# A change to a kernel

A Trainium2 kernel in raw Bass. Each change is traced through the code before it is run; then its result is given, and at the end why.

## The inputs

From the reference program:

~~~python
D_MODEL = 1024
BATCH = 1
SEQ = 512
DEPTH = 2
HEAD_DIM = 64
GM_GROUPS = 4
GM_CHUNK = 128
GM_WIDTH = GM_GROUPS * HEAD_DIM
DA_HEADS = 4
DA_QK_DIM = HEAD_DIM // 2
DA_V_DIM = HEAD_DIM
DA_QK_WIDTH = DA_HEADS * 2 * DA_QK_DIM
DA_WIDTH = DA_HEADS * DA_V_DIM
NSA_HEADS = 8
NSA_KV_GROUPS = 2
NSA_WIDTH = NSA_HEADS * HEAD_DIM
NSA_KV_WIDTH = NSA_KV_GROUPS * HEAD_DIM
CMP_LEN = 32
CMP_STRIDE = 16
CMP_HIDDEN = 256
SLC_LEN = 64
SLC_TOPK = 16
WIN = 512
FORCE_BONUS = 1000.0
Q_BLOCK = 128
SLC_Q_BLOCK = 64
D_FF = 2816
ROPE_THETA = 10000.0
EPS = 1e-6
N_MOD = 9
D_MIX = GM_WIDTH + DA_WIDTH + NSA_WIDTH
IN_WIDTHS = (GM_WIDTH, GM_WIDTH,
             DA_QK_WIDTH, DA_QK_WIDTH, DA_WIDTH,
             NSA_WIDTH, NSA_KV_WIDTH, NSA_KV_WIDTH, NSA_KV_WIDTH,
             NSA_KV_WIDTH, NSA_KV_WIDTH, NSA_KV_WIDTH, 3 * NSA_HEADS)
D_IN = 2 * GM_WIDTH + 2 * DA_QK_WIDTH + DA_WIDTH + NSA_WIDTH + 6 * NSA_KV_WIDTH + 3 * NSA_HEADS
DEPTH_2 = 1
D_MIX_2 = D_MODEL
def setup_inputs(seed=0):
    out = dict(first_inputs(seed))
    for name, value in second_inputs(seed + 1).items():
        if name != "x":
            out[name + "_2"] = value
    return out
def setup_inputs(seed=0):
    import zlib
    import numpy as np
    out = dict(_drawn_inputs(seed))
    spreads = {}
    factors = {'gm_ln_g': 5.217, 'da_lambda': 8.0, 'da_sub_g': 4.984, 'nsa_cmp_pe': 28.253}
    for name, (base, spread) in spreads.items():
        noise = np.random.default_rng([zlib.crc32(name.encode()), seed]).standard_normal(out[name].shape)
        drawn = base * np.exp(spread * noise) if base else spread * noise
        out[name] = __import__('jax').numpy.asarray(drawn.astype(out[name].dtype))
    for name, factor in factors.items():
        out[name] = (out[name] * factor).astype(out[name].dtype)
    return out
~~~

## The kernel

This version passes the check below. Parts that the changes do not touch are left out, as marked.

~~~python
import math
from contextlib import ExitStack
import numpy as np
import concourse.bass as bass
from concourse import mybir
F32 = mybir.dt.float32
U32 = mybir.dt.uint32
F32R = mybir.dt.float32r
BF16 = mybir.dt.bfloat16
ALU = mybir.AluOpType
ACT = mybir.ActivationFunctionType
X = mybir.AxisListType.X
P = 128
D = 1024
S = 512
L = 2
KD = D // P
TT = S // P
FF = 2816
KF = FF // P
HD = 64
NC = (S - 32) // 16 + 1
EPS = 1e-6
LN_EPS = 1e-5
# ... lines 25 to 27 left out
TOP = 16
# ... lines 29 to 35 left out
P_BADA, P_NG, P_LNG, P_BS, P_SUBG, P_LAMV, P_PE, P_ALL = 0, 72, 96, 352, 608, 609, 737, 784
Q_CAW, Q_CAB, Q_NG, Q_NB, Q_PSC, Q_CCW, Q_L1G, Q_L1B, Q_FG, Q_ALL = 0, 62, 64, 66, 68, 70, 76, 84, 92, 112
GU, DQ, DK, NQ, KC, VC, KS, KW, NZ = 0, 2, 4, 6, 10, 12, 14, 15, 16
TG, TD, TVS, TVW, TGT, NTOK = 0, 256, 512, 640, 768, 792
class Chain:
# ... lines 41 to 45 left out
    def add(self, ins):
        ins.then_inc(self.sem, 1)
        self.n += 1
    def wait(self):
        self.eng.wait_ge(self.sem, self.base + self.n)
        if self.passed is not None:
            self.eng.sem_inc(self.passed, 1)
# ... lines 53 to 58 left out
    def leave(self, turns):
        assert self.n == self.per, (self.n, self.per)
        self.base, self.n = 0, self.outer + turns * self.per
def semaphores(nc, ctx, names, stage):
    sems = {}
    for n in names.split():
        n, _, many = n.partition("*")
        own = [ctx.enter_context(nc.semaphore(f"{stage}_{n}{k}" if many else f"{stage}_{n}")) for k in range(int(many or 1))]
        sems[n] = own if many else own[0]
    return sems
def zero(sp, sems):
    for own in sems.values():
        for s in own if isinstance(own, list) else [own]:
            sp.sem_clear(s)
class Handover:
    def __init__(self):
        self.before, self.now = None, None
    def take(self, nc, stage, names):
        ctx = ExitStack()
        self.now = (ctx, semaphores(nc, ctx, names, stage))
        return self.now[1]
# ... lines 80 to 82 left out
    def leave(self):
        if self.before is not None:
            self.before[0].close()
        self.before = self.now
def modulate(nc, T, link, n):
    c = slice(24 * n, 24 * n + 16)
    link(nc.vector.tensor_tensor(T.mod[:, c], T.raw[:, c], T.par[:, P_BADA + 24 * n:P_BADA + 24 * n + 16], ALU.add))
    link(nc.vector.scalar_tensor_tensor(T.gain[:, 8 * n:8 * n + 8], T.mod[:, 24 * n + 8:24 * n + 16], 1.0,
                                        T.par[:, P_NG + 8 * n:P_NG + 8 * n + 8], ALU.add, ALU.mult))
def modulate_gate(nc, T, link, n):
    c = slice(24 * n + 16, 24 * n + 24)
    link(nc.vector.tensor_tensor(T.mod[:, c], T.raw[:, c], T.par[:, P_BADA + 24 * n + 16:P_BADA + 24 * n + 24], ALU.add))
    if n != 1:
        link(nc.vector.tensor_scalar(T.mod[:, c], T.mod[:, c], 0.5, None, ALU.mult))
# ... lines 97 to 183 stand in the diff
    def __init__(self, nc, T, M, first):
        self.nc, self.T, self.M, self.first = nc, T, M, first
    def ahead(self, sp=None, act=None, pool=None, pe=None):
        if sp is not None:
            for j in range(2):
                sp.sem_inc(self.M["w_in"][j], 32)
        if act is not None:
            act.sem_inc(self.M["w_hi"], 3)
        if pool is not None:
            pool.sem_inc(self.M["w_lo"], 5)
        if pe is not None:
            pe.sem_inc(self.M["w_mm"], 4)
    def load(self, sp, i, j):
        sp.wait_ge(self.M["w_lo"], i * 4 + j + 1)
        sp.dma_start(self.T.wraw[:, j % 2], self.T.d["wts"][self.first + i * 4 + j]).then_inc(self.M["w_in"][j % 2], 16)
    def landed(self, sp, n):
        sp.wait_ge(self.M["w_in"][n % 2], 16 * (n // 2) + 16)
    def round(self, act, i, j):
        act.wait_ge(self.M["w_in"][j % 2], i * 32 + 16 * (j // 2) + 16)
        act.wait_ge(self.M["w_mm"], i * 4 + j + 1)
        self.nc.scalar.activation(self.T.whi[:, j % 4], self.T.wraw[:, j % 2], ACT.Copy).then_inc(self.M["w_hi"], 1)
    def rest(self, pool, i, j):
        pool.wait_ge(self.M["w_hi"], i * 4 + j + 1)
        self.nc.gpsimd.tensor_tensor(self.T.wlo[:, j % 4], self.T.wraw[:, j % 2], self.T.whi[:, j % 4].bitcast(F32),
                                     ALU.subtract).then_inc(self.M["w_lo"], 1)
# ... lines 209 to 214 left out
    def slices(self, pe, i, j, out, xh, xl, k0, kt, first, last, x_split):
        pe.wait_ge(self.M["w_lo"], i * 4 + j + 3)
# ... lines 217 to 221 left out
        mm.then_inc(self.M["w_mm"], 1)
    def times(self, pe, i, j, out, xh, xl):
        self.slices(pe, i, j, out, [xh[:, k] for k in range(KD)], [xl[:, k] for k in range(KD)], 0, KD, True, True, None)
    def pair(self, pe, out, xh, xl, x_hi, x_lo, n=0, done=0, order=range(KD)):
        pe.wait_ge(self.M["w_lo"], n + 4)
        for at, k in enumerate(order):
# ... lines 228 to 238 left out
def keep_busy(nc, T, pe, out, n, width=S):
    for _ in range(n):
        nc.tensor.matmul(out[:, 0:width], T.const[:, C_IDENT:C_IDENT + P], T.const[:, 0:width], start=True, stop=True,
                         skip_group_check=True)
HALVES = (slice(0, S // 2), slice(S // 2, S))
class Sums:
    def __init__(self, nc, T, M, acc, sq, ps):
        self.nc, self.T, self.M, self.acc, self.sq, self.ps = nc, T, M, acc, sq, ps
# ... lines 247 to 257 left out
    def add(self, pool, o):
        pool.wait_ge(self.M["n_sq"], o + 1)
        if o >= 2:
            pool.wait_ge(self.M["n_acc"], o - 1)
        self.nc.gpsimd.tensor_tensor(self.acc, self.acc, self.sq[:, o % 2], ALU.add).then_inc(self.M["n_acc"], 1)
# ... lines 263 to 269 left out
    def root(self, act):
# ... lines 271 to 275 left out
    def spread(self, pe):
        spread(self.nc, self.T, pe, self.M["n_rstd"], self.T.psN)
def token_sums(nc, T, out, x, first, last, tiles=range(TT)):
    for t in tiles:
        mm = nc.tensor.matmul(out[:, t:t + 1], x[:, t * P:(t + 1) * P], T.const[:, C_ONES:C_ONES + 1],
                              start=first and t == 0, stop=last and t == TT - 1, skip_group_check=True)
    return mm
def widen(nc, T, dve, sem):
    nc.vector.reciprocal(T.inv[:, :], T.root[:, :]).then_inc(sem, 1)
    dve.wait_ge(sem, 1)
    wide = T.wide[:, :].rearrange("p (t m) -> p t m", t=TT)
    for a in range(2):
        nc.vector.tensor_copy(wide[:, 2 * a:2 * a + 2], T.inv[:, 2 * a:2 * a + 2].unsqueeze(2).to_broadcast([P, 2, P])
                              ).then_inc(sem, 1)
def spread(nc, T, pe, sem, out):
    for t in range(TT):
        pe.wait_ge(sem, t // 2 + 2)
        mm = nc.tensor.matmul(out[:, t * P:(t + 1) * P], T.wide[:, t * P:(t + 1) * P], T.const[:, C_IDENT:C_IDENT + P],
                              start=True, stop=True, skip_group_check=True)
    return mm
N_SEMS = "n_u n_hi n_lo "
def norm_split(nc, T, M, u, hi, lo, gain, shift, act=None, dve=None):
    slots = u.shape[1]
    for k in range(KD + 1):
        if act is not None and k < KD:
            act.wait_ge(M["n_u"], k + 1)
            nc.scalar.activation(hi[:, k], u[:, k % slots], ACT.Identity, bias=shift[:, k:k + 1]).then_inc(M["n_hi"], 1)
        if dve is not None:
            if k < KD:
                if slots == 2 and k >= 2:
                    dve.wait_ge(M["n_lo"], k - 1)
                nc.vector.scalar_tensor_tensor(u[:, k % slots], T.xT[:, k], gain[:, k:k + 1], T.psN[:, :],
                                               ALU.mult, ALU.mult).then_inc(M["n_u"], 1)
            if k:
                dve.wait_ge(M["n_hi"], k)
                nc.vector.scalar_tensor_tensor(lo[:, k - 1], u[:, (k - 1) % slots], shift[:, k - 1:k],
                                               hi[:, k - 1].bitcast(F32), ALU.add,
                                               ALU.subtract).then_inc(M["n_lo"], 1)
def split(nc, M, x, hi, lo, dve):
    for k in range(KD):
        dve.wait_ge(M["x_hi"], k + 1)
        nc.vector.tensor_tensor(lo[:, k], x[:, k], hi[:, k].bitcast(F32), ALU.subtract).then_inc(M["x_lo"], 1)
FFN_T, PROJ_T, OUT_T = 2 * KF + 3 * KD, NZ, KD
FFN_SEMS = (N_SEMS + S_SEMS + Q_SEMS + "f_silu f_prod f_ahi f_act f_res f_par f_ch f_lam f_exp f_pre "
# ... lines 320 to 325 stand in the diff
    UP = 2 * KF
    PIECES = ((0, 8), (8, 7), (15, 7))
    EARLY = 0 if which else 7
    ahead = which and layer + 1 < L
    col0, dots = (0, 16 * ahead) if which else (16 + 4 * EARLY, 56 - 4 * EARLY)
    mod_layer = layer + which
# ... lines 332 to 339 stand in the diff
            ahe = c2.enter_context(nc.sbuf_tensor("f_ahe" + T.tag + str(which), [P, KF - KL, S], F32R))
            ale = c2.enter_context(nc.sbuf_tensor("f_ale" + T.tag + str(which), [P, KF - KL, S], F32R))
# ... lines 342 to 347 stand in the diff
        a32 = sb("f_a32", [P, 2, S])
        lt = sb("f_lt", [P, 16])
        some = sb("m_some", [P, 48])
        with ExitStack() as c2:
            hh = c2.enter_context(nc.sbuf_tensor("f_hh" + T.tag + str(which), [P, KD, S], F32R))
            hl = c2.enter_context(nc.sbuf_tensor("f_hl" + T.tag + str(which), [P, KD, S], F32R))
        wrow = sb("m_wrow", [P, 3, 2, D])
# ... lines 355 to 360 stand in the diff
        with nc.Block() as block:
            @block.sync
# ... lines 363 to 377 stand in the diff
                if ahead:
                    sp.dma_start(T.par[:, :], T.d["par"][layer + 1]).then_inc(M["f_par"], 16)
                for n in range(UP, UP + 3):
                    W.load(sp, n // 4, n % 4)
                rows = 0
                for o in range(KD):
                    while rows < dots // 2 and 2 * rows < sum(split[:o + 1]):
                        if rows < 3:
                            sp.wait_ge(M["w_mm"], UP + 4)
                        else:
                            sp.wait_ge(M["m_dot"], 4 * EARLY + 2 * (rows - 3) + 3)
                        sp.dma_start(wrow[:, rows % 3], T.d["ada"][mod_layer, col0 // 2 + rows]
                                     ).then_inc(M["m_row"][rows % 3], 16)
                        rows += 1
                    for n in range(UP + 3 + 3 * o, min(UP + 6 + 3 * o, FFN_T + 4)):
                        W.load(sp, n // 4, n % 4)
                W.load(sp, (FFN_T + 3) // 4, 3)
                for n in (2, 3):
                    W.landed(sp, FFN_T + n)
# ... lines 397 to 403 stand in the diff
                for o in range(KD):
                    for n in range(UP + 3 + 3 * o, UP + 6 + 3 * o):
                        W.rest(pool, n // 4, n % 4)
                    if 1 <= o < KD - 1:
                        Q.add(pool, o)
# ... lines 409 to 426 stand in the diff
                nc.scalar.activation(lt[:, 3:4], T.eps[:, 0:1], ACT.Sqrt).then_inc(M["f_pre"], 1)
                for o in range(KD):
                    for n in range(UP + 3 + 3 * o, UP + 6 + 3 * o):
                        W.round(act, n // 4, n % 4)
                    Q.square(act, o, M["f_res"])
                Q.root(act)
# ... lines 433 to 441 stand in the diff
                        pe.wait_ge(M["f_prod"], i * 2 + j // 2 + 1)
                        W.times(pe, i, j, ps[:, j], hh, hl)
                for o in range(KD):
                    if o >= 2:
                        pe.wait_ge(M["f_res"], o - 1)
                    for c, (k0, kt) in enumerate(PIECES):
# ... lines 448 to 450 left out
                        W.slices(pe, n // 4, n % 4, psD[:, o % 2], hi, lo, k0, kt, c == 0, c == 2,
                                 M["f_act"] if o == 0 else None)
                Q.total(pe, psD[:, 0])
                keep_busy(nc, T, pe, psD[:, 0], 4, P)
                Q.spread(pe)
# ... lines 456 to 462 stand in the diff
                    dve.wait_ge(M["w_mm"], i * 4 + 2 * g + 6)
                    nc.vector.tensor_tensor(a32[:, g], sg[:, g], ps[:, 2 * g + 1], ALU.mult).then_inc(M["f_prod"], 1)
                    dve.wait_ge(M["f_prod"], i * 2 + g + 3)
                    nc.vector.tensor_copy(hi, a32[:, g]).then_inc(M["f_ahi"], 1)
                    dve.wait_ge(M["f_ahi"], i * 2 + g + 1)
                    nc.vector.tensor_tensor(lo, a32[:, g], hi.bitcast(F32), ALU.subtract).then_inc(M["f_act"], 1)
                if EARLY:
                    with dve.Fori(0, EARLY) as i:
                        for g in range(2):
                            gated(i, g, ah[:, i * 2 + g], al[:, i * 2 + g])
                            dve.wait_ge(M["m_early"][g], i * 16 + 16)
# ... lines 474 to 476 left out
                        dve.wait_ge(M["m_dot"], i * 4 + 5)
                        nc.vector.tensor_copy(T.raw[:, bass.ds(i * 4 + 16, 4)], some[:, 0:4]).then_inc(M["m_raw"], 1)
# ... lines 479 to 496 left out
                for o in range(KD):
                    for _ in range(split[o]):
                        j = d // 2
                        dve.wait_ge(M["m_row"][j % 3], 16 * (j // 3) + 16)
# ... lines 501 to 527 left out
def proj_mix(nc, T, layer):
    with ExitStack() as ctx:
        M = T.sems.take(nc, "proj_mix", N_SEMS + S_SEMS + "p_rope p_wt p_hi p_lo p_tmm p_tout z_act z_dve "
                                "r_w r_rot r_t1 r_rope r_ch r_var r_root r_tri r_vn r_gelu r_sq r_sg r_y r_sig "
                                "c_w1 c_pe c_zero c_mm1 c_silu c_turn c_hid c_mm2 c_k c_rot")
        sb = lambda n, s, t=F32: ctx.enter_context(nc.sbuf_tensor(n + T.tag, s, t))
        hh = sb("p_hh", [P, KD, S], F32R)
        hl = sb("p_hl", [P, KD, S], F32R)
# ... lines 536 to 552 left out
        W = Stream(nc, T, M, layer * LAYER_T + FFN_T)
# ... lines 554 to 561 left out
        shift = T.mod[:, 24:32]
        norm = (nc, T, M, h, hh, hl, T.gain[:, 8:16], shift)
# ... lines 564 to 569 left out
        with nc.Block() as block:
# ... lines 571 to 591 left out
            def _(pool):
                W.ahead(pool=pool)
                def blocks(kv):
                    made = 8 * kv
                    for g in range(2):
                        pool.wait_ge(M["z_dve"], 2 * kv + g + 1)
                        src = T.z[:, (KC, VC)[kv] + g, :].rearrange("p (c l two) -> p l c two", two=2, l=8)
# ... lines 599 to 626 left out
            def _(act):
# ... lines 628 to 641 left out
                for s in range(ROPE0 + 1, PROJ_T + 1):
                    z = Z_ORDER[s - 1]
                    act.wait_ge(M["w_mm"], s + 4)
                    if z >= DQ:
                        scale = 32 ** -0.5 if DQ <= z < DK else 64 ** -0.5 if NQ <= z < NQ + 4 else 1.0
# ... lines 647 to 849 left out
def soft_attention(nc, T):
# ... lines 851 to 855 left out
    SLOTS, LAG = 4, 3
# ... lines 857 to 870 left out
    with ExitStack() as ctx:
        M = T.sems.take(nc, "soft_attention", "a_s a_nm a_e a_rc a_pr a_ch a_t a_te a_td a_pv a_o "
                                "a_cs a_cm a_ce a_cp a_ct a_cte a_gate b_sq b_sum b_mean b_root b_wide b_mm b_y")
# ... lines 874 to 883 left out
        sq = sb("a_sq", [P, 2, S])
        root = sb("a_root", [P, 16])
# ... lines 886 to 899 left out
            def _(sp):
                T.sems.zero_before(sp)
# ... lines 902 to 1050 left out
            def _(pool):
                def weigh(g):
                    _, t, i, s = place(g)
                    n = P * (i + 1)
                    q = g % SLOTS
                    at = TGT + 3 * t + 1 + s
                    pool.wait_ge(M["a_rc"], g - G0 + 1)
                    for h in range(2):
                        nc.gpsimd.tensor_scalar(pb[:, q, h, 0:n], pb[:, q, h, 0:n], rc[:, q, h:h + 1],
                                                T.tok[:, i, at + 12 * h:at + 12 * h + 1], ALU.mult,
                                                ALU.mult).then_inc(M["a_pr"], 1)
                for g in range(G0, G):
                    weigh(g)
# ... lines 1064 to 1172 left out
        M = T.sems.take(nc, "out_proj", S_SEMS + Q_SEMS + "x_hi x_lo o_res o_pre")
# ... lines 1174 to 1176 left out
        sq = ctx.enter_context(nc.sbuf_tensor("o_sq" + T.tag, [P, 2, S], F32))
        pre = ctx.enter_context(nc.sbuf_tensor("o_pre" + T.tag, [P, 16], F32))
        W = Stream(nc, T, M, at)
        ps = ctx.enter_context(nc.psum_tensor("o_ps" + T.tag, [P, 4, S], F32))
# ... lines 1181 to 1183 left out
            def _(sp):
                T.sems.zero_before(sp)
                W.ahead(sp=sp)
                for n in range(4, OUT_T + 4):
                    W.load(sp, n // 4, n % 4)
                for n in (2, 3):
                    W.landed(sp, OUT_T + n)
            @block.scalar
            def _(act):
                W.ahead(act=act)
                for k in range(KD):
                    nc.scalar.activation(yh[:, k], T.y[:, k], ACT.Copy).then_inc(M["x_hi"], 1)
                W.round(act, 0, 3)
                nc.scalar.activation(pre[:, 0:1], T.eps[:, 0:1], ACT.Sqrt).then_inc(M["o_pre"], 1)
                for o in range(KD):
                    n = o + 4
                    if n < OUT_T + 3:
                        W.round(act, n // 4, n % 4)
                    Q.square(act, o, M["o_res"])
                Q.root(act)
            @block.gpsimd
            def _(pool):
                W.ahead(pool=pool)
                W.rest(pool, 0, 3)
                for o in range(KD):
                    n = o + 4
                    if n < OUT_T + 3:
                        W.rest(pool, n // 4, n % 4)
                    if 1 <= o < KD - 1:
                        Q.add(pool, o)
            @block.tensor
            def _(pe):
                W.ahead(pe=pe)
                keep_busy(nc, T, pe, ps[:, 3], 1)
                W.pair(pe, ps, yh, yl, M["x_hi"], M["x_lo"])
                for n in range(2, OUT_T):
                    if n >= 4:
                        pe.wait_ge(M["o_res"], n - 3)
                    W.times(pe, n // 4, n % 4, ps[:, n % 4], yh, yl)
                Q.total(pe, ps[:, 0])
                keep_busy(nc, T, pe, ps[:, 0], 4, P)
                Q.spread(pe)
            @block.vector
            def _(dve):
                split(nc, M, T.y, yh, yl, dve)
                for o in range(KD):
                    dve.wait_ge(M["w_mm"], o + 5)
                    for t in (slice(0, S),) if o < KD - 1 else HALVES:
                        xt = T.xT[:, o, t]
                        nc.vector.scalar_tensor_tensor(xt, ps[:, o % 4, t], T.mod[:, o + 40:o + 41], xt, ALU.mult,
                                                       ALU.add).then_inc(M["o_res"], 1)
                Q.rstd(dve)
# ... lines 1236 to 1239 left out
def second_mix(nc, T):
# ... lines 1241 to 1243 left out
    PADA, PADP, PADC = 32, 16, 2
# ... lines 1245 to 1247 left out
    scale = HD ** -0.5
# ... lines 1249 to 1259 left out
        M = T.sems.take(nc, "second_mix", S_SEMS + "x_f x_hi x_lo p_wt v_tmm z_act z_dve "
                                "v_w v_pad v_diag v_ch v_conv v_dmm v_dc v_win v_pool v_mu v_cen v_sq v_var v_root v_rcp "
                                "v_nrm v_sc v_y k_c k_s k_sig k_scan k_w k_t k_te k_pv k_o "
                                "o_first o_piv o_low o_res n_acc n_sqa l_part l_mu l_msb l_cen l_cp l_sq l_sum l_var l_pre l_root n_rstd")
# ... lines 1264 to 1270 left out
        sg = sb("m_sg", [P, 2, S])
        chs = sb("m_chs", [P, 2, S])
        stay = sb("k_stay", [P, 2, sum(widths)])
        take = sb("k_take", [P, 2, sum(widths)])
# ... lines 1275 to 1282 left out
        first = sb("v_first", [P, 2, 16])
# ... lines 1284 to 1289 left out
        psD = T.psN
# ... lines 1291 to 1294 left out
        q1 = T.q1
        W = Stream(nc, T, M, L * LAYER_T)
# ... lines 1297 to 1301 left out
        def bank(name):
            return psZ[:, uses.index(name) % 2]
# ... lines 1304 to 1311 left out
            def _(sp):
                T.sems.zero_before(sp)
                W.ahead(sp=sp)
                sp.dma_start(pw[:, :, :], T.d["pw"]).then_inc(M["v_w"], 16)
                for n in range(4, 8):
                    W.load(sp, n // 4, n % 4)
                sp.dma_start(wt[:, :, :], T.d["wtok2"]).then_inc(M["p_wt"], 16)
                for n in range(8, MIX_T + 4):
                    W.load(sp, n // 4, n % 4)
                for n in (2, 3):
                    W.landed(sp, MIX_T + n)
# ... lines 1323 to 1549 left out
                def add(out, src, a, by):
                    nc.gpsimd.tensor_tensor(out[:, a, PADP:], src[:, a, PADP:], src[:, a, PADP - by:PADP + S - by],
                                            ALU.add).then_inc(M["v_win"], 1)
# ... lines 1553 to 1732 left out
def flat(tile, row, size, at=0):
    whole = tile[:, :, :].rearrange("p m k -> p (m k)")
    at = row * tile.shape[-1] + at
# ... lines 1736 to 1825 left out
        src = self.T.d["wts"][self.first + n].rearrange("p (a b) -> p a b", a=self.raw(n).shape[1])
# ... lines 1827 to 1831 left out
    def round(self, act, n):
        if n in AHEAD:
            act.wait_ge(self.M["w_ahead"][n - AHEAD[0]], 16)
        else:
            apart = sum(1 for a in AHEAD if a < n and a % 2 == n % 2)
            act.wait_ge(self.M["w_in"][n % 2], 16 * (n // 2 - apart) + 16)
        act.wait_ge(self.M["w_mm"], n + 1 if n < 6 else n + 3)
        hi = self.T.whi[:, self.at(n)].rearrange("p (a b) -> p a b", a=self.raw(n).shape[1])
        self.nc.scalar.activation(hi, self.raw(n), ACT.Copy).then_inc(self.M["w_hi"], 1)
    def rest(self, pool, n):
        pool.wait_ge(self.M["w_hi"], n + 1)
        hi = self.T.whi[:, self.at(n)].rearrange("p (a b) -> p a b", a=self.raw(n).shape[1])
        lo = self.T.wlo[:, self.at(n)].rearrange("p (a b) -> p a b", a=self.raw(n).shape[1])
        self.nc.gpsimd.tensor_tensor(lo, self.raw(n), hi.bitcast(F32), ALU.subtract).then_inc(self.M["w_lo"], 1)
# ... lines 1846 to 1852 left out
def peer(nc, T):
    NQ2 = 2 * PH
    GROUPS = TT * PH
    FIRST, PAIR, FOUR = 96, 2, 4
    LOW, TOPS, SPARE, OWN = 5, 4, 2, SLOTS_OWN
    PARTS = ((0, 4), (4, 4), (4, 8), (8, 8))
    STEP0, PER = 5, len(PARTS)
    ROWS = PAIR * PER
# ... lines 1861 to 1869 left out
    with ExitStack() as ctx:
        M = T.sems.take(nc, "peer", S_SEMS + f"w_ahead*5 x_t x_n x_hi x_lo e_keys e_q e_q0 e_s0 e_s1 e_sc e_sv e_top e_ch e_x e_xo x_c x_cp g_uv*{LOW + TOPS + OWN + SPARE} "
                                "g_dot g_gelu g_w g_diag g_mm g_ln g_wide g_lnp g_al g_ch g_st g_cp g_rt g_fin g_out g_end h_dif h_exp h_pick h_some")
        W = Queries(nc, T, M, L * LAYER_T + MIX_T)
        B, xtok = T.B, T.xtok
        xh, xl, keys, q, scores_kept = T.xh, T.xl, T.keys, T.q, T.kept
        dot, wgt, diag, aid = T.dot, T.wgt, T.diag, T.aid
        rest, st, mv = T.rest, T.st, T.mv
# ... lines 1878 to 1886 left out
        early = [own0 + i for i in range(OWN)] + [2, 4] + [spare0 + i for i in range(SPARE)]
        EARLY = len(early)
# ... lines 1889 to 1894 left out
        earlier = []
# ... lines 1896 to 1906 left out
        with nc.Block() as block:
# ... lines 1908 to 1959 left out
            def _(pe):
# ... lines 1961 to 1989 left out
                def widen(a):
                    pe.wait_ge(M["g_ln"], 16)
                    pe.wait_ge(M["e_q"], NQ2)
                    if a:
                        pe.wait_ge(M["e_sv"], NQ2)
                        pe.wait_ge(M["e_top"], NQ2)
                    for k in range(4):
                        one = T.const[0:8, C_IDENT + 4 * a + k:C_IDENT + 4 * a + k + 1].to_broadcast([8, P])
                        mm = nc.tensor.matmul((psQ, psS)[a][:, k // 2, k % 2 * 256:k % 2 * 256 + 256], one, lnrow, start=True,
                                              stop=True)
                    mm.then_inc(M["g_wide"], 1)
# ... lines 2001 to 2070 left out
            def _(act):
# ... lines 2072 to 2090 left out
                def weights(s):
# ... lines 2092 to 2097 left out
                    for k in range(size):
                        at = j0 % TOP + k
                        nc.scalar.activation(wgt[:, s % 4, k:k + 1], dot[:, s % 4, k:k + 1], ACT.Copy,
                                             scale=T.gates[:, j0 // TOP, at:at + 1]).then_inc(M["g_w"], 1)
# ... lines 2102 to 2104 left out
                    for k in range(size):
                        nc.scalar.activation(diag[:, s % 4, k], ident, ACT.Copy,
                                             scale=wgt[:, s % 4, k:k + 1]).then_inc(M["g_diag"], 1)
                for k in range(KD):
                    act.wait_ge(M["x_t"], k + 1)
                    nc.scalar.activation(T.xT[:, k], tmp[:, k % 2], ACT.Identity,
                                         scale=T.q1[:, Q_L1G + k:Q_L1G + k + 1],
                                         bias=T.q1[:, Q_L1B + k:Q_L1B + k + 1]).then_inc(M["x_n"], 1)
# ... lines 2113 to 2180 left out
            def _(dve):
# ... lines 2182 to 2202 left out
                def kept(u):
                    src, tv, ti = rest[:, 1], B["best"], B["pos"]
# ... lines 2205 to 2353 left out
def build(nc, d):
    T = Tensors()
    T.d = d
    T.sems = Handover()
    with ExitStack() as ctx:
        sb = lambda n, s: ctx.enter_context(nc.sbuf_tensor(n, s, F32))
        T.const = sb("const", [P, C_ALL])
        T.xT = sb("xT", [P, KD, S])
        T.q1 = sb("q1", [P, Q_ALL])
        T.eps = sb("eps", [P, 16])
        T.zero = sb("zero", [P, P])
        with ExitStack() as cw:
            T.wraw = cw.enter_context(nc.sbuf_tensor("wraw", [P, 2, D], F32))
            T.whi = cw.enter_context(nc.sbuf_tensor("whi", [P, 4, D], F32R))
            T.wlo = cw.enter_context(nc.sbuf_tensor("wlo", [P, 4, D], F32R))
# ... lines 2369 to 2371 left out
            T.psN = ctx.enter_context(nc.psum_tensor("psN", [P, S], F32))
# ... lines 2373 to 2407 left out
        T.low = sb("g_low", [P, 5, 2 * D])
        sb("g_hold", [P, 2 * S + TT * D + 4096 + SLOTS_OWN * 2 * D + 2048 + 2048 + 1024 + 3072 + 256 + 128 + small])
        T.top = sb("g_top", [P, 4, 2 * D])
        peer(nc, T)
def first_block(nc, T):
    with ExitStack() as c1:
        s1 = lambda n, s: c1.enter_context(nc.sbuf_tensor(n, s, F32))
        T.crow = s1("crow", [P, D])
        T.par = s1("par", [P, P_ALL])
        T.mod = s1("mod", [P, 80])
# ... lines 2418 to 2424 stand in the diff
            with ExitStack() as c2:
                s2 = lambda n, s: c2.enter_context(nc.sbuf_tensor(n + T.tag, s, F32))
                with ExitStack() as c3:
                    T.zr = c3.enter_context(nc.sbuf_tensor("p_zr" + T.tag, [P, 6, NTOK], F32R))
                T.z = s2("z", [P, NZ, S])
                T.tok = s2("tok", [P, TT, NTOK + 8])
# ... lines 2431 to 2451 left out
    for at, cos, sin, half in ((C_ROTD, C_COSD, C_SIND, 16), (C_ROTN, C_COSN, C_SINN, 32)):
# ... lines 2453 to 2478 left out
def tiles(w, cols):
    k, n = w.shape[0] // P, len(cols) // P
    return w[:, cols].reshape(k, P, n, P).transpose(2, 1, 0, 3).reshape(n, P, k * P)
def columns(v):
    return v.reshape(-1, P).T
def layouts(i):
    a = {}
    c = np.ascontiguousarray
    a["const"], a["rope"] = constants()
# ... lines 2488 to 2493 stand in the diff
        for n in range(3):
            par[l, :, P_NG + 8 * n:P_NG + 8 * n + 8] = columns(i["norm_g"][l, n])
        par[l, :, P_LNG:P_LNG + 256] = i["gm_ln_g"][l][None]
        par[l, :, P_BS:P_BS + 256] = np.repeat(i["gm_b_s"][l].reshape(2, 2, P), 64, axis=1).transpose(1, 0, 2).reshape(P, 256)
        par[l, :, P_SUBG] = np.tile(i["da_sub_g"][l], 2)
        par[l, :, P_LAMV:P_LAMV + 128] = i["da_lambda"][l].reshape(1, 128)
# ... lines 2500 to 2524 left out
                stream.append(tiles(i["w_in"][l], zc)[list(Z_ORDER)])
# ... lines 2526 to 2533 left out
def second_layouts(i, a):
    c = np.ascontiguousarray
    r = np.arange
    q1 = np.zeros((P, Q_ALL), np.float32)
    q1[:, Q_CAW:Q_CAW + 62] = i["conv_a_w_2"][0].reshape(31, 2, P).transpose(2, 1, 0).reshape(P, 62)
    q1[:, Q_CCW:Q_CCW + 6] = i["conv_c_w_2"][0].reshape(3, 2, P).transpose(2, 1, 0).reshape(P, 6)
    for at, n in ((Q_CAB, "conv_a_b_2"), (Q_NG, "norm_a_g_2"), (Q_NB, "norm_a_b_2"), (Q_PSC, "pool_scale_2"),
                  (Q_L1G, "ln1_g_2"), (Q_L1B, "ln1_b_2")):
# ... lines 2542 to 2563 left out
~~~

## The check

Each version is built for the chip and then run in the instruction-level simulator with its race detector on. The run must end, and the outputs must be finite and agree with the reference within bounds. A version can fail by a data race, a semaphore race, a deadlock, NaN or inf, wrong values, a read of memory that it has not written, or a refusal by the build. The simulator fills memory that was never written with NaN and refuses most reads of bytes that still belong to an earlier tile.

## Change 1, to the kernel above

~~~diff
--- before.py
+++ after.py
@@ -97,87 +97,187 @@
 def mod_dot(nc, T, dve, M, row, prod, out, d):
     dve.wait_ge(M["m_dot"], d + 1)
     nc.vector.tensor_tensor_reduce(prod, row, T.crow[:, :], 1.0, 0.0, ALU.mult, ALU.add, out).then_inc(M["m_dot"], 1)
-def first_modulation(nc, T):
-    ROWS = 8
-    with ExitStack() as ctx:
-        M = T.sems.take(nc, "first", "lc_c lc_silu lc_const lc_x*2 lc_par m_row*8 m_dot m_ch m_pre n_sq n_sum n_root n_rstd "
-                                "w_in*4 w_hi w_lo")
-        wrow = ctx.enter_context(nc.sbuf_tensor("m0_wrow", [P, ROWS, 2, D], F32))
-        prod = ctx.enter_context(nc.sbuf_tensor("m0_prod", [P, D], F32))
-        sq = ctx.enter_context(nc.sbuf_tensor("m0_sq", [P, 2, S], F32))
-        third = ctx.enter_context(nc.sbuf_tensor("m0_third", [P, D], F32))
-        pre = ctx.enter_context(nc.sbuf_tensor("m0_pre", [P, 16], F32))
-        psB = ctx.enter_context(nc.psum_tensor("m0_psB", [P, S], F32))
-        raws = [T.wraw[:, 0], T.wraw[:, 1], third[:, :]]
-        with nc.Block() as block:
-            @block.sync
-            def _(sp):
-                sp.dma_start(T.crow[:, :], T.d["c"]).then_inc(M["lc_c"], 16)
-                for j in range(ROWS):
-                    if j == 3:
-                        sp.dma_start(T.const[:, :], T.d["const"]).then_inc(M["lc_const"], 16)
-                        for n in range(3):
-                            sp.dma_start(raws[n], T.d["wts"][n]).then_inc(M["w_in"][n], 16)
-                    if j == 4:
-                        for a in range(2):
-                            sp.dma_start(T.xT[:, 4 * a:4 * a + 4], T.d["xT"][:, 4 * a:4 * a + 4]).then_inc(M["lc_x"][a], 16)
-                    sp.dma_start(wrow[:, j], T.d["ada"][0, j]).then_inc(M["m_row"][j], 16)
-                sp.dma_start(T.par[:, :], T.d["par"][0]).then_inc(M["lc_par"], 16)
-                sp.dma_start(T.q1[:, :], T.d["q1"]).then_inc(M["lc_par"], 16)
-                sp.wait_ge(M["w_lo"], 2)
-                sp.dma_start(T.wraw[:, 1], T.d["wts"][3]).then_inc(M["w_in"][3], 16)
-                sp.wait_ge(M["w_in"][3], 16)
-            @block.scalar
-            def _(act):
-                act.wait_ge(M["lc_c"], 16)
-                nc.scalar.activation(T.crow[:, :], T.crow[:, :], ACT.Silu).then_inc(M["lc_silu"], 1)
-                for n in range(3):
-                    act.wait_ge(M["w_in"][n], 16)
-                    nc.scalar.activation(T.whi[:, n], raws[n], ACT.Copy).then_inc(M["w_hi"], 1)
-                act.wait_ge(M["m_ch"], 3)
-                nc.scalar.activation(pre[:, 0:1], T.eps[:, 0:1], ACT.Sqrt).then_inc(M["m_pre"], 1)
-                for k in range(KD):
-                    act.wait_ge(M["lc_x"][k // 4], 16)
-                    if k >= 2:
-                        act.wait_ge(M["n_sum"], k - 1)
-                    nc.scalar.activation(sq[:, k % 2], T.xT[:, k], ACT.Square).then_inc(M["n_sq"], 1)
-                act.wait_ge(M["n_sum"], KD)
-                nc.scalar.activation(T.root[:, :], T.psN[:, 0:TT], ACT.Sqrt, bias=T.eps[:, 0:1]).then_inc(M["n_root"], 1)
-            @block.tensor
-            def _(pe):
-                pe.wait_ge(M["lc_const"], 16)
-                keep_busy(nc, T, pe, psB, 8)
-                for k in range(KD):
-                    pe.wait_ge(M["n_sq"], k + 1)
-                    token_sums(nc, T, T.psN, sq[:, k % 2], k == 0, k == KD - 1).then_inc(M["n_sum"], 1)
-                    keep_busy(nc, T, pe, psB, 1, 256)
-                spread(nc, T, pe, M["n_rstd"], T.psN)
-                pe.wait_ge(M["m_dot"], 2 * ROWS - 2)
-                keep_busy(nc, T, pe, psB, 3)
-            @block.vector
-            def _(dve):
-                link = Chain(dve, M["m_ch"])
-                link.add(nc.vector.memset(T.eps[:, 0:1], EPS))
-                link.add(nc.vector.memset(T.eps[:, 1:2], LN_EPS))
-                link(nc.vector.memset(T.zero[:, :], 0.0))
-                dve.wait_ge(M["lc_silu"], 1)
-                dve.sem_inc(M["m_dot"], 1)
-                for d in range(2 * ROWS):
-                    j = d // 2
-                    if d == 6:
-                        for n in range(3):
-                            dve.wait_ge(M["w_hi"], n + 1)
-                            nc.vector.tensor_tensor(T.wlo[:, n], raws[n], T.whi[:, n].bitcast(F32),
-                                                    ALU.subtract).then_inc(M["w_lo"], 1)
-                    if d == 12:
-                        dve.wait_ge(M["n_root"], 1)
-                        widen(nc, T, dve, M["n_rstd"])
-                    dve.wait_ge(M["m_row"][j], 16)
-                    mod_dot(nc, T, dve, M, wrow[:, j, d % 2], prod[:, :], T.raw[:, d:d + 1], d)
-                dve.wait_ge(M["m_dot"], 2 * ROWS + 1)
-                dve.wait_ge(M["lc_par"], 32)
-                modulate(nc, T, link, 0)
-        T.sems.leave()
+ON_PE = 6
+TRIO = 3
+def first_products(nc, T, wrow, own, hh, hl, u, prod, ps, psD):
+    third, fourth, sq, xr = own
+    SLOTS = xr.shape[1]
+    M = T.sems.take(nc, "first", "lc_c lc_col lc_silu lc_const lc_x*2 lc_par lc_rest m_row*16 m_dot m_ch m_pre m_pd m_sg m_bg "
+                            "n_sq n_sum n_root n_rstd n_xr n_v n_hi n_lo w_in*6 w_hi w_lo")
+    raws = [T.wraw[:, 0], T.wraw[:, 1], third[:, :], fourth[:, :]]
+    shift, gain, above = T.mod[:, 0:8], T.gain[:, 0:8], T.mod[:, 8:16]
+    scale_at = lambda k: KD + k
+    bank = lambda b: (psD[:, 0], psD[:, 1], ps[:, TRIO])[b % 3]
+    dot_order = [scale_at(0), scale_at(1), 6, 7] + [scale_at(k) for k in range(2, KD)]
+    with nc.Block() as block:
+        @block.sync
+        def _(sp):
+            def row(b):
+                src = T.d["adap"][b] if b < ON_PE else T.d["ada"][0, b // 2][:, b % 2]
+                sp.dma_start(wrow[:, b], src).then_inc(M["m_row"][b], 16)
+            def weights(n):
+                sp.dma_start(raws[n], T.d["wts"][n]).then_inc(M["w_in"][n], 16)
+            def x(a):
+                sp.dma_start(T.xT[:, 4 * a:4 * a + 4], T.d["xT"][:, 4 * a:4 * a + 4]).then_inc(M["lc_x"][a], 16)
+            sp.dma_start(T.ccol[:, :], T.d["ccol"]).then_inc(M["lc_col"], 16)
+            sp.dma_start(T.crow[:, :], T.d["c"]).then_inc(M["lc_c"], 16)
+            row(scale_at(0))
+            row(scale_at(1))
+            x(0)
+            row(6)
+            sp.dma_start(T.const[:, :], T.d["const"]).then_inc(M["lc_const"], 16)
+            sp.dma_start(T.par[:, 0:P_LNG], T.d["par"][0][:, 0:P_LNG]).then_inc(M["lc_par"], 16)
+            x(1)
+            row(0)
+            weights(0)
+            row(7)
+            weights(1)
+            row(1)
+            weights(2)
+            for k in range(2, KD):
+                row(scale_at(k))
+                if k < ON_PE:
+                    row(k)
+                if k == 4:
+                    weights(3)
+            for n in (4, 5):
+                sp.wait_ge(M["w_lo"], n - 3)
+                sp.dma_start(T.wraw[:, n - 4], T.d["wts"][n]).then_inc(M["w_in"][n], 16)
+            sp.dma_start(T.par[:, P_LNG:], T.d["par"][0][:, P_LNG:]).then_inc(M["lc_rest"], 16)
+            sp.dma_start(T.q1[:, :], T.d["q1"]).then_inc(M["lc_rest"], 16)
+            for n in (4, 5):
+                sp.wait_ge(M["w_in"][n], 16)
+            sp.wait_ge(M["lc_rest"], 32)
+        @block.scalar
+        def _(act):
+            act.wait_ge(M["lc_col"], 16)
+            nc.scalar.activation(T.ccol[:, :], T.ccol[:, :], ACT.Silu).then_inc(M["lc_silu"], 1)
+            act.wait_ge(M["lc_c"], 16)
+            nc.scalar.activation(T.crow[:, :], T.crow[:, :], ACT.Silu).then_inc(M["lc_silu"], 1)
+            act.wait_ge(M["m_ch"], 3)
+            nc.scalar.activation(T.eps[:, 12:13], T.eps[:, 0:1], ACT.Sqrt).then_inc(M["m_pre"], 1)
+            for k in range(KD):
+                act.wait_ge(M["lc_x"][k // 4], 16)
+                if k >= 2:
+                    act.wait_ge(M["n_sum"], k - 1)
+                nc.scalar.activation(sq[:, k % 2], T.xT[:, k], ACT.Square).then_inc(M["n_sq"], 1)
+            act.wait_ge(M["n_sum"], KD)
+            nc.scalar.activation(T.root[:, :], T.psN[:, 0:TT], ACT.Sqrt, bias=T.eps[:, 0:1]).then_inc(M["n_root"], 1)
+            def round_weights(n):
+                act.wait_ge(M["w_in"][n], 16)
+                nc.scalar.activation(T.whi[:, n], raws[n], ACT.Copy).then_inc(M["w_hi"], 1)
+            for n in range(TRIO):
+                round_weights(n)
+            act.wait_ge(M["lc_par"], 16)
+            act.wait_ge(M["m_bg"], 1)
+            for k in range(KD):
+                if k == 5:
+                    round_weights(3)
+                if k < ON_PE:
+                    act.wait_ge(M["m_pd"], k + 1)
+                    found = bank(k)[:, k:k + 1]
+                else:
+                    act.wait_ge(M["m_dot"], dot_order.index(k) + 2)
+                    found = T.raw[:, k:k + 1]
+                nc.scalar.activation(shift[:, k:k + 1], found, ACT.Identity,
+                                     bias=T.par[:, P_BADA + k:P_BADA + k + 1]).then_inc(M["m_sg"], 1)
+                at = scale_at(k)
+                act.wait_ge(M["m_dot"], dot_order.index(at) + 2)
+                nc.scalar.activation(gain[:, k:k + 1], T.raw[:, at:at + 1], ACT.Identity,
+                                     scale=T.par[:, P_NG + k:P_NG + k + 1], bias=above[:, k:k + 1]).then_inc(M["m_sg"], 1)
+                act.wait_ge(M["m_sg"], 2 * k + 2)
+                act.wait_ge(M["n_xr"], k + 1)
+                nc.scalar.activation(hh[:, k], xr[:, k % SLOTS], ACT.Identity, scale=gain[:, k:k + 1],
+                                     bias=shift[:, k:k + 1]).then_inc(M["n_hi"], 1)
+        @block.gpsimd
+        def _(pool):
+            def rest(n):
+                pool.wait_ge(M["w_hi"], n + 1)
+                nc.gpsimd.tensor_tensor(T.wlo[:, n], raws[n], T.whi[:, n].bitcast(F32), ALU.subtract).then_inc(M["w_lo"], 1)
+            for n in range(TRIO):
+                rest(n)
+            for k in range(KD):
+                pool.wait_ge(M["n_hi"], k + 1)
+                pool.wait_ge(M["n_v"], k + 1)
+                nc.gpsimd.tensor_tensor(hl[:, k], u[:, k % 2], hh[:, k].bitcast(F32), ALU.subtract).then_inc(M["n_lo"], 1)
+                if k == 5:
+                    rest(3)
+        @block.tensor
+        def _(pe):
+            def found(b):
+                pe.wait_ge(M["m_row"][b], 16)
+                if b >= 3:
+                    pe.wait_ge(M["m_sg"], 2 * (b - 3) + 1)
+                for c in range(KD):
+                    mm = nc.tensor.matmul(bank(b)[:, b:b + 1], wrow[:, b, c * P:(c + 1) * P], T.ccol[:, c:c + 1],
+                                          start=c == 0, stop=c == KD - 1, skip_group_check=True)
+                mm.then_inc(M["m_pd"], 1)
+            def trio(k):
+                w = slice(k * P, (k + 1) * P)
+                pe.wait_ge(M["n_hi"], k + 1)
+                for j in range(TRIO):
+                    nc.tensor.matmul(ps[:, j], T.whi[:, j, w], hh[:, k], start=k == 0, stop=False)
+                    nc.tensor.matmul(ps[:, j], T.wlo[:, j, w], hh[:, k], start=False, stop=False)
+                pe.wait_ge(M["n_lo"], k + 1)
+                for j in range(TRIO):
+                    nc.tensor.matmul(ps[:, j], T.whi[:, j, w], hl[:, k], start=False, stop=k == KD - 1)
+            pe.wait_ge(M["lc_const"], 16)
+            keep_busy(nc, T, pe, psD[:, 1], 4)
+            for k in range(KD):
+                pe.wait_ge(M["n_sq"], k + 1)
+                token_sums(nc, T, T.psN, sq[:, k % 2], k == 0, k == KD - 1).then_inc(M["n_sum"], 1)
+                keep_busy(nc, T, pe, psD[:, 1], 1, 256)
+            pe.wait_ge(M["lc_silu"], 1)
+            found(0)
+            spread(nc, T, pe, M["n_rstd"], T.psN).then_inc(M["n_rstd"], 1)
+            found(1)
+            pe.wait_ge(M["w_lo"], TRIO)
+            for k in range(KD):
+                if k + 2 < ON_PE:
+                    found(k + 2)
+                trio(k)
+        @block.vector
+        def _(dve):
+            link = Chain(dve, M["m_ch"])
+            link.add(nc.vector.memset(T.eps[:, 0:1], EPS))
+            link.add(nc.vector.memset(T.eps[:, 1:2], LN_EPS))
+            link(nc.vector.memset(T.zero[:, :], 0.0))
+            dve.wait_ge(M["lc_silu"], 2)
+            dve.sem_inc(M["m_dot"], 1)
+            def dot(d):
+                b = dot_order[d]
+                dve.wait_ge(M["m_row"][b], 16)
+                mod_dot(nc, T, dve, M, wrow[:, b], prod, T.raw[:, b:b + 1], d)
+            def scaled(k):
+                if k >= SLOTS:
+                    dve.wait_ge(M["n_hi"], k - SLOTS + 1)
+                    dve.wait_ge(M["n_v"], k - SLOTS + 1)
+                nc.vector.tensor_tensor(xr[:, k % SLOTS], T.xT[:, k], T.psN[:, :], ALU.mult).then_inc(M["n_xr"], 1)
+            def moved(k):
+                dve.wait_ge(M["m_sg"], 2 * k + 2)
+                dve.wait_ge(M["n_xr"], k + 1)
+                if k >= 2:
+                    dve.wait_ge(M["n_lo"], k - 1)
+                nc.vector.tensor_scalar(u[:, k % 2], xr[:, k % SLOTS], gain[:, k:k + 1], shift[:, k:k + 1], ALU.mult,
+                                        ALU.add).then_inc(M["n_v"], 1)
+            for d in range(3):
+                dot(d)
+            dve.wait_ge(M["lc_par"], 16)
+            nc.vector.scalar_tensor_tensor(above, T.par[:, P_BADA + 8:P_BADA + 16], 1.0, T.par[:, P_NG:P_NG + 8], ALU.add,
+                                           ALU.mult).then_inc(M["m_bg"], 1)
+            dve.wait_ge(M["n_root"], 1)
+            widen(nc, T, dve, M["n_rstd"])
+            dot(3)
+            dve.wait_ge(M["n_rstd"], 4)
+            for k in range(2):
+                scaled(k)
+            for k in range(2, KD):
+                moved(k - 2)
+                scaled(k)
+                dot(k + 2)
+            moved(KD - 2)
+            moved(KD - 1)
+    T.sems.leave()
 S_SEMS = "w_in*2 w_hi w_lo w_mm "
 Q_SEMS = "n_sq n_acc n_sum n_root n_rstd "
 class Stream:
@@ -320,6 +420,7 @@
             "m_row*3 m_early*2 m_dot m_raw")
 LAYER_T = 2 * FFN_T + PROJ_T + OUT_T
 def ffn(nc, T, layer, which):
+    begun = layer == 0 and which == 0
     m = 2 * which
     shift, gain = T.mod[:, 24 * m:24 * m + 8], T.gain[:, 8 * m:8 * m + 8]
     gate = T.mod[:, 48 * which + 16:48 * which + 24]
@@ -332,8 +433,9 @@
     split = ((3, 3, 3, 3, 2, 2, 0, 0) if ahead else (0,) * KD) if which else (4, 4, 4, 4, 4, 4, 4, 0)
     KL = 16
     with ExitStack() as ctx:
-        M = T.sems.take(nc, f"ffn{which}", FFN_SEMS)
         sb = lambda n, s, t=F32: ctx.enter_context(nc.sbuf_tensor(n + T.tag + str(which), s, t))
+        with ExitStack() as c2:
+            wrow0 = c2.enter_context(nc.sbuf_tensor("m0_wrow" + T.tag + str(which), [P, 16, D], F32))
         ah = sb("f_ah", [P, KL, S], F32R)
         al = sb("f_al", [P, KL, S], F32R)
         with ExitStack() as c2:
@@ -342,6 +444,9 @@
         with ExitStack() as c2:
             erow = c2.enter_context(nc.sbuf_tensor("m_erow" + T.tag + str(which), [P, 2, 2, D], F32))
             eprod = c2.enter_context(nc.sbuf_tensor("m_eprod" + T.tag + str(which), [P, D], F32))
+        with ExitStack() as c2:
+            own = [c2.enter_context(nc.sbuf_tensor("m0_" + n + T.tag + str(which), s, F32))
+                   for n, s in (("third", [P, D]), ("fourth", [P, D]), ("sq", [P, 2, S]), ("xr", [P, 6, S]))]
         c3 = ctx.enter_context(ExitStack())
         c3.enter_context(nc.sbuf_tensor("f_hold" + T.tag + str(which), [P, 2 * (KF - KL), S], F32R))
         sg = sb("f_sg", [P, 2, S])
@@ -355,6 +460,9 @@
         prod = sb("m_prod", [P, D])
         ps = ctx.enter_context(nc.psum_tensor("f_ps" + T.tag + str(which), [P, 4, S], F32))
         psD = ctx.enter_context(nc.psum_tensor("f_psD" + T.tag + str(which), [P, 2, S], F32))
+        if begun:
+            first_products(nc, T, wrow0, own, hh, hl, sg, a32[:, :, :].rearrange("p a t -> p (a t)"), ps, psD)
+        M = T.sems.take(nc, f"ffn{which}", FFN_SEMS)
         W = Stream(nc, T, M, layer * LAYER_T + (FFN_T + PROJ_T + OUT_T if which else 0))
         Q = Sums(nc, T, M, a32[:, 0], sg, T.psN)
         norm = (nc, T, M, sg, hh, hl, gain, shift)
@@ -363,15 +471,22 @@
             def _(sp):
                 T.sems.zero_before(sp)
                 W.ahead(sp=sp)
+                if begun:
+                    for j in range(2):
+                        sp.sem_inc(M["w_in"][j], 16)
                 if EARLY:
-                    for g in range(2):
-                        sp.dma_start(erow[:, g], T.d["ada"][mod_layer, 8 + g]).then_inc(M["m_early"][g], 16)
-                    with sp.Fori(1, EARLY) as i:
-                        for j in range(4):
+                    def early(i, tiles):
+                        for j in tiles:
                             W.load(sp, i, j)
                         for g in range(2):
                             sp.wait_ge(M["m_dot"], i * 4 + 2 * g - 1)
                             sp.dma_start(erow[:, g], T.d["ada"][mod_layer, i * 2 + 8 + g]).then_inc(M["m_early"][g], 16)
+                    for g in range(2):
+                        sp.dma_start(erow[:, g], T.d["ada"][mod_layer, 8 + g]).then_inc(M["m_early"][g], 16)
+                    if begun:
+                        early(1, (2, 3))
+                    with sp.Fori(1 + begun, EARLY) as i:
+                        early(i, range(4))
                 with sp.Fori(max(EARLY, 1), KF // 2) as i:
                     for j in range(4):
                         W.load(sp, i, j)
@@ -397,7 +512,11 @@
             @block.gpsimd
             def _(pool):
                 W.ahead(pool=pool)
-                with pool.Fori(0, KF // 2) as i:
+                if begun:
+                    pool.sem_inc(M["w_lo"], 1)
+                    for j in range(3):
+                        W.rest(pool, 1, j)
+                with pool.Fori(int(begun), KF // 2) as i:
                     W.rest(pool, i, 3)
                     for j in range(3):
                         W.rest(pool, i + 1, j)
@@ -409,18 +528,25 @@
             @block.scalar
             def _(act):
                 W.ahead(act=act)
-                norm_split(*norm, act=act)
+                if begun:
+                    act.sem_inc(M["w_hi"], 1)
+                else:
+                    norm_split(*norm, act=act)
                 def silu(i, g):
                     act.wait_ge(M["w_mm"], i * 4 + 2 * g + 5)
                     act.wait_ge(M["f_prod"], i * 2 + g + 1)
                     nc.scalar.activation(sg[:, g], ps[:, 2 * g], ACT.Silu).then_inc(M["f_silu"], 1)
-                with act.Fori(0, KF // 2) as i:
-                    W.round(act, i, 3)
+                def two_units(i):
                     silu(i, 0)
                     W.round(act, i + 1, 0)
                     W.round(act, i + 1, 1)
                     silu(i, 1)
                     W.round(act, i + 1, 2)
+                if begun:
+                    two_units(0)
+                with act.Fori(int(begun), KF // 2) as i:
+                    W.round(act, i, 3)
+                    two_units(i)
                 if not which:
                     act.wait_ge(M["f_lam"], 1)
                     nc.scalar.activation(lt[:, 0:2], lt[:, 0:2], ACT.Exp).then_inc(M["f_exp"], 1)
@@ -433,9 +559,12 @@
             @block.tensor
             def _(pe):
                 W.ahead(pe=pe)
-                keep_busy(nc, T, pe, ps[:, 3], 2)
-                W.pair(pe, ps, hh, hl, M["n_hi"], M["n_lo"])
-                for j in (2, 3):
+                if begun:
+                    pe.sem_inc(M["w_mm"], TRIO)
+                else:
+                    keep_busy(nc, T, pe, ps[:, 3], 2)
+                    W.pair(pe, ps, hh, hl, M["n_hi"], M["n_lo"])
+                for j in (3,) if begun else (2, 3):
                     W.times(pe, 0, j, ps[:, j], hh, hl)
                 with pe.Fori(1, KF // 2) as i:
                     for j in range(4):
@@ -456,7 +585,8 @@
             @block.vector
             def _(dve):
                 dve.sem_inc(M["f_prod"], 2)
-                norm_split(*norm, dve=dve)
+                if not begun:
+                    norm_split(*norm, dve=dve)
                 dve.sem_inc(M["m_dot"], 1)
                 def gated(i, g, hi, lo):
                     dve.wait_ge(M["f_silu"], i * 2 + g + 1)
@@ -2418,7 +2548,7 @@
         T.gain = s1("gain", [P, 32])
         T.raw = s1("raw", [P, 112])
         T.lam = s1("lam", [P, 16])
-        first_modulation(nc, T)
+        T.ccol = s1("ccol", [P, 64])[:, 0:KD]
         for layer in range(L):
             T.tag = str(layer)
             ffn(nc, T, layer, 0)
@@ -2488,6 +2618,8 @@
     a["xT"] = c(i["x"][0].T.reshape(KD, P, S).transpose(1, 0, 2))
     a["c"] = c(np.broadcast_to(i["c"], (P, D)))
     a["ada"] = c(i["w_ada"].transpose(0, 2, 1).reshape(L, 36, 2, P, D).transpose(0, 1, 3, 2, 4))
+    a["ccol"] = c(columns(i["c"]))
+    a["adap"] = c(i["w_ada"][0][:, 0:ON_PE * P].reshape(KD, P, ON_PE, P).transpose(2, 1, 0, 3).reshape(ON_PE, P, D))
     par = np.zeros((L, P, P_ALL), np.float32)
     for l in range(L):
         par[l, :, P_BADA:P_BADA + 72] = columns(i["b_ada"][l])
~~~

### Trace

1. Hunks in order.
- Hunk 1: `first_modulation` becomes `first_products`. Shift columns 0..5 come from PE (`found`, banks `psD[:,0]`, `psD[:,1]`, `ps[:,3]`). The norm goes through `xr`, `u`, `hh`, `hl`. `trio` writes `ps[:,0..2]`. New semaphores: `lc_col`, `lc_rest`, `m_pd`, `m_sg`, `m_bg`, `n_xr`, `n_v`, `n_hi`, `n_lo`, `m_row*16`, `w_in*6`.
- Hunks 2 to 5: `begun`; `wrow0` and `own` allocated in closed scopes; `take` moved after `first_products`.
- SP, Pool, ACT, PE, DVE hunks of `ffn`, when `begun`: pre-increments on SP, Pool, ACT and PE, peeled first trips on SP, Pool and ACT, and no `norm_split` on DVE.
- `T.ccol`, layouts `ccol`, `adap`.

2. Aliasing. `wrow0` is 16·1024·4 = 64 KiB, equal to `ah` + `al` (2·16·512·4). `own` is 4+4+4+12 = 24 KiB. It starts where `ahe`/`erow` start, and `f_hold` is 12·512·4 = 24 KiB, so `sg` and `a32` lie beyond it. `hh`/`hl` share bytes with `wrow`, which `first_products` does not touch. PSUM use is `psN` 1 + `ps` 4 + `psD` 2 = 7 banks, and `psB` is gone. Growth is `ccol`, 256 bytes.

3. `m_dot` counts. `dot_order` = [8,9,6,7,10,...,15], ten dots. `sem_inc` gives 1, and dot d waits for d+1 and leaves d+2. ACT waits `index+2`, which matches. The loop's `dot(k+2)` covers d = 4..9. `prod` is `a32` flattened to [P,1024], the same width as `crow`. SP issues rows 8,9,6,0,7,1, then 10..15 and 2..5, so all 16 are loaded.

4. Deadlock between ACT and DVE? ACT at k needs the dot of `scale_at(k)`, index k+2 for k ≥ 2. DVE trip k runs `moved(k-2)`, which needs `m_sg` ≥ 2k−2 (ACT trip k−2, dot index ≤ k, issued earlier), then `scaled(k)` and `dot(k+2)`. At k=6, `scaled(6)` waits `n_hi` ≥ 1, met by ACT trip 0, and `n_v` ≥ 1, met by `moved(0)`. At k=7 it waits for 2 on each, and `moved(1)` came earlier. `moved(k)` waits `n_lo` ≥ k−1. Pool first does `rest(0..2)`, which needs `w_hi` 3 from ACT before its loop. `rest(3)` after k=5 needs `round_weights(3)` at ACT's k=5. No cycle appears.

5. `psN`. ACT reads `psN[:,0:TT]` and raises `n_root`. DVE waits for it, and `widen` takes `n_rstd` to 3. `spread` waits for 2 and 3, then its last matmul makes 4. DVE waits `n_rstd` ≥ 4 before `scaled`, so the read follows the write.

6. Banks of `found`. The mapping is b=0→`psD0`, 1→`psD1`, 2→`ps3`, 3→`psD0`, 4→`psD1`, 5→`ps3`. The Trainium skill, "PSUM — Partial Sum Buffer", says two engines on one bank and quadrant collide even at disjoint columns, so each reuse needs a guard.
- `found(3)` waits `m_sg` ≥ 1, the shift activation of k=0.
- `found(4)` waits for 3 and `found(5)` for 5, the shift reads of k=1 and k=2. All `m_sg` increments come from ACT's FIFO queue.
- ACT reads `bank(k)` after `m_pd` ≥ k+1.
- `keep_busy` on `psD[:,1]` precedes `found(1)` on PE, and the same page states that matmuls complete in program order.
- `start=c == 0` opens each group, and `trio`'s groups sit in other banks.
PE order is found(2), trio(0), found(3), ..., and of the `found` groups `trio(k)` needs none beyond `found(k)`, already issued.

7. Operands of `found`. `adap[b][p, c*128+m]` = `w_ada[c*128+p, b*128+m]`, and `ccol[p,c]` = `c[c*128+p]`, assuming `w_ada[0]` is [D, 9D] as the `ada` transpose implies. The output is shift element b·128+m on partition m. `ccol` is silu'd first, and PE waits `lc_silu` ≥ 1. The `d["ccol"]` and `d["adap"]` declarations are in lines left out. The gain is raw·ng + (b+1)·ng = (raw+b+1)·ng, equal to `modulate`. `P_LNG` = 96 covers both `P_BADA` and `P_NG`. Pool's operands are all in SBUF.

8. Same-engine hazards. ACT waits `m_sg` ≥ 2k+2 before using `gain`/`shift` as pointers. DVE waits `n_xr` ≥ k+1 before `moved`. `u[k%2]` is rewritten only after `n_lo` ≥ k−1. `wraw[0]` is reloaded after `w_lo` ≥ 1 and `wraw[1]` after `w_lo` ≥ 2. `rest(n)` follows `w_hi` n+1, so ACT's read is also done.

9. End of the first block on PE. The last `trio` matmul carries no `then_inc`. In the next block PE does `sem_inc(w_mm, 3)`, giving 7, a sequencer action. ACT's `silu(0,0)` waits `w_mm` ≥ 5 and reads `ps[:,0]`. `W.round(act,1,0)` then overwrites `whi[:,0]`. Both depend on the block boundary draining PE. The old block also ended in unsignalled `keep_busy` matmuls, but those had no reader, so they prove nothing. The Trainium skill does not say what the boundary does. The question stays open, and no printed line shows a failure.

10. Stream counters when `begun`. Start values are `w_in` 48/48, `w_hi` 4, `w_lo` 6, `w_mm` 7.
- ACT `round(1,0)` needs `w_in0` ≥ 48 and `w_mm` ≥ 5; tile 4 is in `wraw0`. `round(1,1)` needs 48 and 6; tile 5 is in `wraw1`. `round(1,2)` needs 64 and 7.
- Pool `rest(1,j)` needs `w_hi` ≥ 5, 6, 7 and takes `w_lo` to 7, 8, 9.
- SP `load(1,2)` waits `w_lo` ≥ 7, after `rest(1,0)` has read `wraw0`. `load(1,3)` waits for 8.
- PE `times(0,3)` needs `w_lo` ≥ 6; slot 3 was filled by `round_weights(3)`/`rest(3)`. It makes `w_mm` 8.
- ACT at i=1: `round(1,3)` needs `w_in1` ≥ 64 and `w_mm` ≥ 8, so slot 3 is free.
- DVE `gated(0,0)` needs `w_mm` ≥ 6 (`ps1` from trio) and `gated(0,1)` needs 8.
The totals equal the normal path: tile n rested gives `w_lo` = n+3.

11. SP's own pre-increment against DMA counts. `w_in0` holds 48 before `load(1,2)` adds 16, and only one DMA per semaphore is in flight because each load waits on `w_lo`. A wait for 48 can be met only through SP's 32+16. `early(1,(2,3))` keeps the `m_dot` waits 3 and 5, and the loop resumes at i=2.

12. Removed norm in `ffn`. `norm_split` carried `n_u`, `n_hi` and `n_lo`. Their PE consumer `W.pair` is also removed. `silu` writes `sg` after `f_prod` ≥ 1, and earlier `sg` readers belong to the first block. `T.raw[:,0:6]` is now never written. The old first block's `modulate(…, 0)` is gone, and `modulate_gate` 0 reads columns 16..23. Whether the DVE tail (lines 479 to 527) reads those raw columns is left out. `erow` overlaps `third`/`fourth`/`sq` and the first two slots of `xr`, and is written by DMA before any read.

13. Weighing. No printed line shows a certain fault: the counts agree, the banks are guarded and the algebra matches. The riskiest closed access is PE's reuse of `psD0`/`psD1`/`ps3` against ACT's column reads, closed by `pe.wait_ge(M["m_sg"], 2 * (b - 3) + 1)`. The open risk is the unsignalled trio tail of step 9, which would show as a data race if the block boundary does not drain PE. The forecast is a pass.

Verdict before the run: it passes the check (chance of passing: 66 in 100).

### Result

The version passed the check. It also gave the right result on a Trainium2 chip.

## Why change 1 passed

A near version failed with a data race:

~~~text
PsumBankConflict: PSUM bank conflict (core 0): Activation READ(f_psD00) and the earlier PE WRITE(f_psD00) both use PSUM bank 5, partitions 0-31, and nothing orders them: the earlier instruction is PE instruction #61 and engine Activation is only synchronized with PE instructions through #52.
Prior Instruction I-297 :  PE Matmult out=[dt.float32@f_psD00_set+1:[[1024, 128], [1, 1]]] in=[dt.float32@ccol_set+4:[[64, 128], [1, 1]], dt.float32@m0_wrow00_set+1536:[[16384, 128], [1, 128]]] start_tensor_calc=False stop_tensor_calc=False tile_size=(128, 128) tile_position=(0, 0) 
[cut]
~~~

From that version to this one:

~~~diff
--- before.py
+++ after.py
@@ -108,4 +108,5 @@
     shift, gain, above = T.mod[:, 0:8], T.gain[:, 0:8], T.mod[:, 8:16]
     scale_at = lambda k: KD + k
+    bank = lambda b: (psD[:, 0], psD[:, 1], ps[:, TRIO])[b % 3]
     dot_order = [scale_at(0), scale_at(1), 6, 7] + [scale_at(k) for k in range(2, KD)]
     with nc.Block() as block:
@@ -175,5 +176,5 @@
                 if k < ON_PE:
                     act.wait_ge(M["m_pd"], k + 1)
-                    found = psD[:, 0, k:k + 1]
+                    found = bank(k)[:, k:k + 1]
                 else:
                     act.wait_ge(M["m_dot"], dot_order.index(k) + 2)
@@ -206,6 +207,8 @@
             def found(b):
                 pe.wait_ge(M["m_row"][b], 16)
+                if b >= 3:
+                    pe.wait_ge(M["m_sg"], 2 * (b - 3) + 1)
                 for c in range(KD):
-                    mm = nc.tensor.matmul(psD[:, 0, b:b + 1], wrow[:, b, c * P:(c + 1) * P], T.ccol[:, c:c + 1],
+                    mm = nc.tensor.matmul(bank(b)[:, b:b + 1], wrow[:, b, c * P:(c + 1) * P], T.ccol[:, c:c + 1],
                                           start=c == 0, stop=c == KD - 1, skip_group_check=True)
                 mm.then_inc(M["m_pd"], 1)
~~~

The riskiest new lines are the six `found(b)` groups, which write one column of PSUM each while ACT reads the column of an earlier group. The rule is in the Trainium skill, "PSUM — Partial Sum Buffer": two engines on one bank and quadrant collide even at disjoint columns.

The near version wrote all six into `psD[:, 0, b:b + 1]`. ACT's `act.wait_ge(M["m_pd"], k + 1)` orders its read only after `found(k)`, and PE goes on to `found(1)`. The message shows that pair. I-297 writes `f_psD00_set+1`, which is column 1, with `ccol_set+4`. ACT is synchronized through #52 and the write is #61, so the reader is likely the shift activation of k=0. Message and page agree.

This version closes it in two parts. `bank = lambda b: (psD[:, 0], psD[:, 1], ps[:, TRIO])[b % 3]` puts three consecutive groups in three banks, and both the writer and the reader use `bank`. Where a bank comes round again, `pe.wait_ge(M["m_sg"], 2 * (b - 3) + 1)` waits for 1, 3 and 5, the shift reads of k=0, 1 and 2. With those lines the check passed, and the chip run gave the right result.

The trace in hindsight. The forecast was right. Step 6 decided it: it mapped b=0..5 to `psD0`, `psD1`, `ps3` twice over and closed each reuse with `m_sg` ≥ 1, 3, 5, the lines that the near version lacked. Step 12 goes too far in saying that `T.raw[:,0:6]` is never written: the first block no longer writes it, but `col0, dots = (0, 16 * ahead) if which` points to dots for columns 0..15 in the second `ffn` of layer 0, for layer 1. Step 9 called the boundary question open but missed printed evidence: the old block's `spread(nc, T, pe, M["n_rstd"], T.psN)` was unsignalled too, and `norm_split` read `T.psN` in the next block of a kernel that passed. The pass with the race detector on settles step 9's doubt about the unsignalled `trio` tail for the check, and step 12's doubt about `T.raw[:,0:6]`. Step 9 rested on what the block boundary does, which is not printed. Steps 2, 7 and 12 rested on left-out allocations, declarations and the DVE tail, and step 7 also assumed the shape of `w_ada`.

To carry over. When a change has PE produce several small results in PSUM for another engine to read one by one, check that the group being written and the column being read lie in different banks or quadrants wherever nothing orders the two. Also check that PE waits for something that shows the read done, here the reader's increment, before it writes to that bank again.
